# A change to a kernel

A Trainium2 kernel in Tile. Each change is traced through the code before it is run; then its result is given, and at the end why.

## The inputs

From the reference program:

~~~python
D_MODEL = 1024
BATCH = 1
SEQ = 1024
DEPTH = 2
N_A = DEPTH // 2
N_B = DEPTH - N_A
CHUNK = 128
D_GATE = D_MODEL
N_GROUPS = 8
GROUP_DIM = D_GATE // N_GROUPS
N_HEADS = 8
HEAD_DIM = 64
V_DIM = 2 * HEAD_DIM
QK_WIDTH = N_HEADS * 2 * HEAD_DIM
V_WIDTH = N_HEADS * V_DIM
Q_BLOCK = 128
D_FF = int(math.ceil(8 * D_MODEL / 3 / 256) * 256)
EPS = 1e-6
kernel_name = "yoco_gmlp_diffattn_alibi_swiglu"
_drawn_inputs = setup_inputs
def setup_inputs(seed: int = 0) -> dict:
    key = jax.random.key(seed)
    ks = jax.random.split(key, 20)
    f32 = jnp.float32
    def w(k, shape, fan_in):
        return jax.random.normal(k, shape, f32) * (fan_in ** -0.5)
    def gain(k, shape):
        return 1.0 + 0.05 * jax.random.normal(k, shape, f32)
    return {
        "x": jax.random.normal(ks[0], (BATCH, SEQ, D_MODEL), f32),
        "a_norm": gain(ks[1], (N_A, D_MODEL)),
        "a_w_in": w(ks[2], (N_A, D_MODEL, 2 * D_GATE), D_MODEL),
        "a_v_norm": gain(ks[3], (N_A, D_GATE)),
        "a_w_sp": w(ks[4], (N_A, N_GROUPS, CHUNK, CHUNK), CHUNK),
        "a_b_sp": 1.0 + 0.1 * jax.random.normal(ks[5], (N_A, N_GROUPS, CHUNK), f32),
        "a_w_out": w(ks[6], (N_A, D_GATE, D_MODEL), D_GATE),
        "ffn_norm": gain(ks[7], (DEPTH, D_MODEL)),
        "ffn_w_gu": w(ks[8], (DEPTH, D_MODEL, 2 * D_FF), D_MODEL),
        "ffn_w_down": w(ks[9], (DEPTH, D_FF, D_MODEL), D_FF),
        "kv_norm": gain(ks[10], (D_MODEL,)),
        "kv_w": w(ks[11], (D_MODEL, QK_WIDTH + V_WIDTH), D_MODEL),
        "b_norm": gain(ks[12], (N_B, D_MODEL)),
        "b_w_q": w(ks[13], (N_B, D_MODEL, QK_WIDTH), D_MODEL),
        "b_lambda": 0.1 * jax.random.normal(ks[14], (N_B, 4, HEAD_DIM), f32),
        "b_subln": gain(ks[15], (N_B, V_DIM)),
        "b_w_o": w(ks[16], (N_B, V_WIDTH, D_MODEL), V_WIDTH),
        "final_norm": gain(ks[17], (D_MODEL,)),
    }
def setup_inputs(seed=0):
    import zlib
    import numpy as np
    out = dict(_drawn_inputs(seed))
    spreads = {}
    factors = {'b_norm': 2.912}
    for name, (base, spread) in spreads.items():
        noise = np.random.default_rng([zlib.crc32(name.encode()), seed]).standard_normal(out[name].shape)
        drawn = base * np.exp(spread * noise) if base else spread * noise
        out[name] = __import__('jax').numpy.asarray(drawn.astype(out[name].dtype))
    for name, factor in factors.items():
        out[name] = (out[name] * factor).astype(out[name].dtype)
    return out
~~~

## The kernel

This version passes the check below. Parts that the changes do not touch are left out, as marked.

~~~python
import math
from contextlib import ExitStack, contextmanager
import concourse.bass as bass
import concourse.tile as tile
from concourse import mybir
from concourse.masks import make_identity
from concourse._compat import with_exitstack
F32 = mybir.dt.float32
F32R = mybir.dt.float32r
BF16 = mybir.dt.bfloat16
AF = mybir.ActivationFunctionType
ALU = mybir.AluOpType
PSUM = bass.MemoryType.PSUM
P = 128
D = 1024
S = 1024
KD = D // P
# ... lines 18 to 20 left out
H = 8
EPS = 1e-6
BIG = 3.0e38
# ... lines 24 to 26 left out
class Tensor:
# ... lines 28 to 33 left out
    def _keep(self, i):
        if self.kept is not None:
# ... lines 36 to 38 left out
    def note(store, name, i):
        store.setdefault(name, []).append(i.ins)
    @contextmanager
    def keep(self, store, name):
        before = self.kept
        if name:
            self.kept = store.setdefault(name, [])
        yield
        self.kept = before
    def order(self, store, names):
        line = [i for n in names for i in store[n]]
        info = mybir.DependencyInfo(mybir.DependencyClass.NoSync, mybir.DependencyReason.DATA)
        for a, b in zip(line, line[1:]):
            self.tc.add_manual_dep(b, a.name, info, reason="order of issue")
@with_exitstack
def trunk(ctx, tc, out, x, a_norm, w_z, w_u, gv, w_spT, b_sp, w_out, ffn_norm, w_gu, w_down,
          kv_norm, w_k, w_v, b_norm, w_q, b_lambda, b_subln, w_o, final_norm):
    nc = tc.nc
    V, A, G = nc.vector, nc.scalar, nc.gpsimd
    T = Tensor(tc, nc.tensor)
    def pool(stack, name, bufs=1, **kw):
        return stack.enter_context(tc.tile_pool(name=name, bufs=bufs, reuse_waits="tile", **kw))
    def right(stack, name, bufs=1):
        return pool(stack, name, bufs, side="right")
    const = ctx.enter_context(tc.tile_pool(name="const", bufs=1))
    right(ctx, "even").tile([P, 8], F32, name="even")
# ... lines 65 to 75 left out
    A.activation(junk[:, :1], mhalf, AF.Gelu_apprx_tanh)
# ... lines 77 to 84 left out
    def new_x(src=None):
        ts = [xs.tile([P, D], F32, name="x", tag="xs") for _ in range(NT)]
        ts = ts[4:] + ts[:4]
        for t in range(NT):
            if src is not None:
                nc.sync.dma_start(out=ts[t], in_=src[t])
        return ts
    def rstd_of(ss, scale, name):
        m = sm.tile([P, 1], F32, name=name + "_m", tag="s_m")
        V.tensor_scalar(m, ss, scale, EPS, ALU.mult, ALU.add)
# ... lines 95 to 99 left out
    class Norm:
        def __init__(self, c, acc, sq):
            self.c, self.n, self.acc, self.sq, self.parts = c, c.stop - c.start, acc, sq, []
        def add(self, x, last=False):
            part = self.acc if not self.parts else self.sq()
            A.activation(part, x[:, self.c], AF.Square)
# ... lines 106 to 109 left out
        def finish(self, col, row, name=None):
            nt = self.n // P
            with T.keep(line, name and name + ("col",)):
                for j in range(nt):
                    for i, p in enumerate(self.parts):
# ... lines 115 to 117 left out
            if name:
                T.note(line, name + ("mean",), i)
            r = sm.tile([P, 4], F32, name="nr4")
            marks["pow"] = G.tensor_tensor(r[:, :nt], m[:, :nt], mhalf.broadcast_to([P, nt]), op=ALU.pow).ins
            with T.keep(line, name and name + ("row",)):
                for j in range(nt):
                    T.transpose(row[:, j * P:j * P + P], r[:, j:j + 1].broadcast_to([P, P]), ident)
            return r
    def scale(x, c, row, gain=None):
        n = c.stop - c.start
        if gain is None:
            return V.tensor_tensor(x[:, c], x[:, c], row[:, :n], op=ALU.mult)
        return V.scalar_tensor_tensor(x[:, c], x[:, c], gain, row[:, :n], ALU.mult, ALU.mult)
    def split(hi, lo, src):
        A.copy(hi, src)
        return V.tensor_tensor(lo, src, hi.bitcast(F32), op=ALU.subtract)
    def new_hT(*pools):
        hi, lo = [], []
        for h in range(2):
            hp = pools[h % len(pools)]
            hi.append(hp.tile([P, KD, 512], F32R, name="hT_hi", tag="hT"))
            lo.append(hp.tile([P, KD, 512], F32R, name="hT_lo", tag="hT"))
        return hi, lo
    class Pieces:
        def __init__(self, raw_pool, raw_tag, w_pools, pattern):
            self.raw, self.raw_tag, self.w, self.pattern, self.n = raw_pool, raw_tag, w_pools, pattern, 0
        def __call__(self, ap, gain=None, raw=None, parts=1):
            if raw is None:
                raw = self.raw.tile([P, 1024], F32, name="raw", tag=self.raw_tag)
            for c in (slice(0, 512), slice(512, 1024)) if parts == 2 and gain is None else (slice(0, 1024),):
# ... lines 148 to 150 left out
            hi = p.tile([P, 1024], F32R, name="w_hi")
            lo = p.tile([P, 1024], F32R, name="w_lo")
            if gain is None:
                for i in range(parts):
                    c = slice(i * 1024 // parts, (i + 1) * 1024 // parts)
                    split(hi[:, c], lo[:, c], raw[:, c])
            elif gain.shape[1] == 2:
                for k in range(2):
                    c = slice(k * 512, k * 512 + 512)
                    A.activation(hi[:, c], raw[:, c], AF.Copy, scale=gain[:, k:k + 1])
                    i = V.scalar_tensor_tensor(lo[:, c], raw[:, c], gain[:, k:k + 1], hi[:, c].bitcast(F32), ALU.mult, ALU.subtract)
                    T.note(line, ("vlo", self.n), i)
            else:
                v = raw.rearrange("p (k c) -> p k c", c=P)
                G.tensor_tensor(v, v, gain.unsqueeze(2).broadcast_to([P, KD, P]), op=ALU.mult)
                for i in range(parts):
                    c = slice(i * 1024 // parts, (i + 1) * 1024 // parts)
                    split(hi[:, c], lo[:, c], raw[:, c])
            return hi, lo
    def mm3(ps, terms, name=None):
        n = len(terms)
        for i, ((ah, al), (bh, bl)) in enumerate(terms):
# ... lines 173 to 176 left out
    line = {}
    def proj_rows(mmp, hT, get_piece, ncb, post, name, skip=0):
        hi, lo = hT
        for cb in range(ncb):
            ws = [get_piece(cb, kp) for kp in range(4)]
            for t in range(0 if cb else skip, NT):
                h, c = t // 4, slice((t % 4) * P, (t % 4) * P + P)
                ps = mmp.tile([P, 512], F32, name="mm")
                terms = []
                for k in range(KD):
                    wh, wl = ws[k // 2]
                    cs = slice((k % 2) * 512, (k % 2) * 512 + 512)
                    terms.append(((hi[h][:, k, c], lo[h][:, k, c]), (wh[:, cs], wl[:, cs])))
                mm3(ps, terms, (name, cb, t))
                post(cb, t, ps)
    x_v = x.rearrange("(k p) s -> k p s", p=P)
    out_v = out.rearrange("(k p) s -> k p s", p=P)
    fgains = []
    xscr = [tc.dram_tile([NT, P, D], F32, name=f"xscr{i}") for i in range(4)]
    ascr = [tc.dram_tile([7, NF // 2, P, 512], F32, name=f"ascr{i}") for i in range(2)]
    vscr = tc.dram_tile([H, P, NT, 2 * P], F32R, name="vscr")
    oscr = tc.dram_tile([2, P, H, S], F32R, name="oscr")
    def ffn_up(entry, layer, ascr):
        with ExitStack() as st:
            xt = entry.xt
# ... lines 202 to 208 stand in the diff
            for n in ("B11", "B21", "T1", "T2", "B22", "T3", "T4"):
# ... lines 210 to 231 stand in the diff
                    names.insert(i, ("sum", 1, 1, m))
                T.order(line, names)
            else:
                T.order(line, [("outlo", 2, 0), ("sum", 0, 0, 0), ("sum", 0, 0, 1), ("outlo", 2, 1), ("sum", 0, 0, 2), ("sum", 0, 0, 3), ("outlo", 2, 2)])
                wl = lambda i: ("outlo", 6, i)
                sc = lambda k: ("scale", 0, 0, k)
                sm_ = lambda m: ("sum", 0, 1, m)
                b = lambda n, k: ("lo", 0, n, k)
# ... lines 240 to 253 stand in the diff
                A.copy(near, src)
                A.copy(w[:, 0], src)
                T.note(line, name, V.tensor_tensor(w[:, 1], near, w[:, 0].bitcast(F32), op=ALU.subtract))
                return w
            def multiply(ps, w, b, start, name):
                for k in range(4):
                    with T.keep(line, name + (k,)):
                        T.matmul(ps, w[:, 0, k], hi[b][:, k], start=start and k == 0, stop=False, skip_group_check=not start)
                        T.matmul(ps, w[:, 0, k], lo[b][:, k], start=False, stop=False, skip_group_check=not start)
                        T.matmul(ps, w[:, 1, k], hi[b][:, k], start=False, stop=k == 3, skip_group_check=not start)
            def snap(name, src, bufs=1):
                r = op.tile([P, 512], F32, name=name, bufs=bufs)
                A.copy(r, src)
                return r
            def sums(j, gu):
                raw = (raw1 if n_raw[0] % 2 else raw0).tile([P, 2, 2, 4, P], F32, name="graw")
                n_raw[0] += 1
                nc.sync.dma_start(out=raw.rearrange("p a b k c -> p (a b k c)"), in_=w_gu[layer, j, gu])
                a11, a12, a21, a22 = raw[:, 0, 0], raw[:, 0, 1], raw[:, 1, 0], raw[:, 1, 1]
                s4, s3, s2, s1 = (sp.tile([P, 4, P], F32, name=n) for n in ("S4", "S3", "S2", "S1"))
                T.note(line, ("S1", layer, j, gu), G.tensor_tensor(s1, a21, a22, op=ALU.add))
                T.note(line, ("S2", layer, j, gu), G.tensor_tensor(s2, s1, a11, op=ALU.subtract))
                T.note(line, ("S3", layer, j, gu), G.tensor_tensor(s3, a11, a21, op=ALU.subtract))
                return a11, a12, a22, s1, s2, s3, s4
            def sum4(j, gu, a12, s2, s4):
                T.note(line, ("S4", layer, j, gu), G.tensor_tensor(s4, a12, s2, op=ALU.subtract))
            def store(j, g, u, place=None):
                (G if j else V).tensor_tensor(g, g, u, op=ALU.mult)
                if place is not None:
                    nc.sync.dma_start(out=ascr[place, j], in_=g)
            def store_sums(j, a11, a12, a21, a22, room):
                s1, s2, s3, s4 = room
                for to, x, y, op_, place in ((s1, a12, a22, ALU.add, 1), (s2, s1, a11, ALU.subtract, 2), (s3, a11, a12, ALU.subtract, 4),
                                             (s4, a21, s2, ALU.subtract, 3)):
                    G.tensor_tensor(to, x, y, op=op_)
                    nc.sync.dma_start(out=ascr[place, j], in_=to)
            def unit(gu, res):
# ... lines 291 to 296 stand in the diff
                yield
# ... lines 298 to 315 stand in the diff
            SUMS = {}
            def finer(n):
                src = [xt[k + (4 if n == "B21" else 0)][:, h0] for k in range(4)]
                halves = lambda t: t.rearrange("p (k c) -> p k c", k=2)
                names = iter(("c211", "c121", "c210", "c211"))
                f, o = {}, {}
                def room(i):
                    f[i] = halves(xt[i][:, h1] if n == "B21" else op.tile([P, 512], F32, name=next(names)))
                def total(i, x, y):
                    for k in range(2):
                        T.note(line, ("f", layer, n), G.tensor_tensor(f[i][:, k], x(k), y(k), op=ALU.subtract))
                def parts(i):
                    t = xs.tile([P, 2, 2, 256], F32R, name="fine", tag="xs")
                    split(t[:, 0], t[:, 1], f[i])
                    o[i] = t[:, 0], t[:, 1]
                q0, q1 = slice(0, 256), slice(256, 512)
                for i in range(3):
                    room(i)
                total(0, lambda k: src[k][:, q1], lambda k: src[k][:, q0])
                total(2, lambda k: src[k + 2][:, q1], lambda k: src[k][:, q1])
                total(1, lambda k: src[k + 2][:, q1], lambda k: f[0][:, k])
                if n == "T4":
                    parts(0)
                room(3)
                total(3, lambda k: src[k + 2][:, q0], lambda k: f[1][:, k])
                for i in range(n == "T4", 4):
                    parts(i)
                q = lambda k, c: (hi[n][:, k, c], lo[n][:, k, c])
                SUMS[n] = {1: q(slice(0, 2), q0), 2: q(slice(2, 4), q0), 3: q(slice(2, 4), q1), 5: o[0], 6: o[1], 7: o[2], 4: o[3]}
            class Finer:
                def __init__(self, j, n, ag, au, ends):
# ... lines 347 to 349 left out
                    a11, a12, a21, a22 = (t[:, i:i + 2] for t in (ag, au) for i in (0, 2))
                    self.s1 = ps["s1"].tile([P, 2, P], F32, name="s1")
                    G.tensor_tensor(self.s1, a21, a22, op=ALU.add)
                    w = weight(ag, ("w", layer, j, n, 1))
                    self.w = {1: w[:, :, 0:2], 2: w[:, :, 2:4]}
                    G.tensor_tensor(a21, a11, a21, op=ALU.subtract)
                    G.tensor_tensor(a11, self.s1, a11, op=ALU.subtract)
                    G.tensor_tensor(a12, a12, a11, op=ALU.subtract)
                def weights(self, i):
                    if i == 5:
                        self.w[5] = weight(self.s1, ("w", layer, self.j, self.n, 5))
# ... lines 361 to 363 left out
                def mul(self, i):
                    ps, start = self.ps[i], i == 1 or i == 2 and self.n == "B21"
# ... lines 366 to 372 left out
            def pair(j):
                c0, c1 = slice(0, 256), slice(256, 512)
                A_ = [sums(j, gu) for gu in range(2)]
                Z, X = ([mmp[i].tile([P, 512], F32, name="mm") for _ in range(n)] for i, n in ((0, 1), (2, 2)))
                W = mmp[0].tile([P, 2, 256], F32, name="mm")
                Z.append(mmp[0].tile([P, 512], F32, name="mm"))
                def product(ps, src, b, gu, start):
                    multiply(ps, weight(src, ("w", layer, j, gu, b)), b, start, (layer, j, gu, b))
# ... lines 381 to 383 left out
                product(X[0], a11g, "B11", 0, True)
                c11g = snap("c110", X[0], 2)
                product(Z[0], s1g, "T1", 0, True)
                c22g = snap("c220", Z[0])
                sum4(j, 0, a12g, s2g, s4g)
                product(X[0], s2g, "T2", 0, False)
                c12g = snap("c120", X[0])
                product(X[1], a11u, "B11", 1, True)
                c11u = snap("c111", X[1])
                product(X[0], s3g, "T3", 0, False)
                add(c22g, X[0])
                product(Z[0], s4g, "B22", 0, False)
                add(c12g, Z[0])
                product(Z[1], s1u, "T1", 1, True)
                c22u = snap("c221", Z[1])
                sum4(j, 1, a12u, s2u, s4u)
                if j == 1:
                    finer("B21")
                    finer("T4")
                fa = Finer(j, "B21", a12g, a12u, (W[:, 0], W[:, 1]))
                add(c11g[:, c0], fa.mul(1))
                add(c11g[:, c0], fa.mul(2))
                fb = Finer(j, "T4", a22g, a22u, (X[0][:, c0], X[1][:, c0]))
                x = fb.mul(1)
                fb.mul(2)
                c21g = snap("c210", X[0])
                add(c21g[:, c0], x)
                product(X[1], s2u, "T2", 1, False)
                c12u = snap("c121", X[1])
                c21u = op.tile([P, 512], F32, name="c211")
                if j == 1:
                    names = [("d", layer, "T4", 3), ("f", layer, "B21")] + [(s, layer, 1, 0) for s in ("S1", "S2", "S3")]
                    T.order(line, names + [("S1", layer, 1, 1), ("S4", layer, 1, 0), ("f", layer, "T4")])
                for f, cg, cu in ((fa, c11g, c11u), (fb, c21g, c21u)):
                    f.weights(5)
                    z = f.mul(5)
                    if f is fa:
                        add(cu[:, c1], z)
                    else:
                        A.copy(cu[:, c1], z)
# ... lines 424 to 427 left out
                for c in (c11g, c21g, c22g, c12g):
                    A.activation(c, c, AF.Silu)
                product(X[1], s3u, "T3", 1, False)
                add(c22u, X[1])
                for f, cg, cu in ((fa, c11g, c11u), (fb, c21g, c21u)):
                    f.weights(7)
                    x = f.mul(7)
                    if f is fa:
                        both = cu.rearrange("p (i c) -> p i c", i=2)
                        V.tensor_tensor(both, both, x.unsqueeze(1).broadcast_to([P, 2, 256]), op=ALU.add)
                    else:
                        A.copy(cu[:, c0], x)
                        add(cu[:, c1], x)
                    x = f.mul(4)
                    if f is fa:
                        add(cu[:, c0], x)
                add(c21u, X[1])
                store(j, c11g, c11u, 0)
                store(j, c22g, c22u, 6)
                store(j, c21g, c21u, 5)
                product(Z[1], s4u, "B22", 1, False)
                add(c12u, Z[1])
                store(j, c12g, c12u)
                store_sums(j, c11g, c12g, c21g, c22g, (c22u, c12u, c11u, c21u))
# ... lines 452 to 458 stand in the diff
                    names += [(layer, 0, gu, b, k) for k in range(4)]
# ... lines 460 to 485 stand in the diff
            for c in (c11, c22, c12):
                A.activation(c, c, AF.Silu)
            c21 = op.tile([P, 512], F32, name="c210")
            A.activation(c21, X, AF.Silu)
            store(0, c11, d11, 0)
            store(0, c22, d22, 6)
            store(0, c12, d12)
            store(0, c21, X1, 5)
            d21 = op.tile([P, 512], F32, name="c211")
            store_sums(0, c11, c12, c21, c22, (d22, d12, d11, d21))
            for j in range(1, NF // 2):
                pair(j)
    class Steps:
        def __init__(self, half, *parts):
            self.at, self.tiles = [], []
            for pool, name, n in parts:
                t = pool.tile([P, n, 512], F32, name=name, tag=name)
                self.at += [(t, i) for i in range(n)]
            assert len(self.at) == half
        def __getitem__(self, i):
            t, k = self.at[i]
            return t[:, k]
        def load(self, src, cuts):
            i = 0
            for n in cuts:
                t, k = self.at[i]
                assert self.at[i + n - 1] == (t, k + n - 1)
                r = nc.sync.dma_start(out=t[:, k:k + n], in_=src(i, i + n).rearrange("n p c -> p n c"))
                i += n
                yield r
    def ffn_down(layer, ascr, xscr, ending):
        half = NF // 2
        with ExitStack() as st:
            def home(side, name, floats=None, bufs=1):
                p = side(st, f"d{name}{layer}", bufs)
                if floats is not None:
                    p.tile([P, floats], F32, name="pad")
                return p
            if layer:
# ... lines 525 to 527 left out
                w2_p, a0_p = home(pool, "w2"), home(pool, "a0")
                ca_p, cw_p = home(pool, "ca", bufs=3), home(pool, "cw", bufs=3)
                w2b_p, a0b_p = home(pool, "w2b"), home(pool, "a0b")
                a1_p, w4_p = home(right, "a1"), home(right, "w4")
            else:
                w2_p, a0_p, w2b_p, a0b_p = (home(pool, n) for n in ("w2", "a0", "w2b", "a0b"))
# ... lines 534 to 536 left out
                np_, a1_p = home(right, "dn", bufs=2), home(right, "a1")
                home(right, "epad", 2048)
                cw_p, ca_p = home(right, "cw", bufs=3), home(right, "ca", bufs=3)
            W2 = Steps(half, (w2_p, "w2", 5), (w2b_p, "w2b", 6))
            A0 = Steps(half, (a0_p, "a0", 5), (a0b_p, "a0b", 6))
            A1, W3, W4 = (Steps(half, (p, n, half)) for p, n in ((a1_p, "a1"), (w3_p, "w3"), (w4_p, "w4")))
            psp = [[pool(st, f"dps{i}{m}{layer}", 1, space=PSUM) for m in range(4)] for i in range(2)]
# ... lines 544 to 547 left out
            def load(to, src, cuts=(5, 3, 3)):
                return list(to.load(src, cuts))[-1]
            def split(p, src, name, o=None):
                o = p.tile([P, 2, 512], F32R, name="cut") if o is None else o
                A.copy(o[:, 0], src)
                T.note(line, name + ("lo",), V.tensor_tensor(o[:, 1], src, o[:, 0].bitcast(F32), op=ALU.subtract))
                return o
            def operands(acts, ws, name, keep=()):
                return [(split(ca_p, acts[i], name, *keep[2 * i:2 * i + 1]), split(cw_p, ws[i], name, *keep[2 * i + 1:2 * i + 2]))
                        for i in range(half)]
            def multiply(ps, ops, start, c=slice(0, 512), whole=None, name=None):
                n = len(ops)
                whole = n if whole is None else whole
                order = [(i, m) for i in range(whole) for m in range(4)] + [(i, m) for m in range(4) for i in range(whole, n)]
                for at, (i, m) in enumerate(order):
# ... lines 563 to 568 left out
            def product(ps, acts, ws, start, name, then=None, whole=None):
                name = ("product", layer, name)
                ops = operands(acts, ws, name)
                if then is not None:
                    to, x, y = then
                    for i in range(half):
                        s = V.tensor_tensor(to[i], x[i], y[i], op=ALU.subtract)
                        T.order({0: [line[name + ("lo",)][2 * i + 1], s.ins]}, [0])
                multiply(ps, ops, start, whole=whole, name=name)
            def add(ps, half, cb, c=slice(0, 512), after=None, name=None):
                for m in range(4):
                    d = xt[cb * 4 + m][:, half * 512 + c.start:half * 512 + c.stop]
                    i = V.tensor_tensor(d, d, ps[m][:, c], op=ALU.add)
                    if name:
                        T.note(line, ("add", layer, name, m), i)
# ... lines 584 to 590 left out
            with tc.issue_after(load(W4, weight(1, 1)).ins):
                xt = new_x(xscr)
            X = four(psp[0])
            product(X, A0, W2, True, 0, (W2, W3, W2))
            load(A0, act(2))
            add(X, 0, 0)
            Z = four(psp[1])
            product(Z, A1, W2, True, 1, (W2, W4, W2))
            load(A1, act(3))
            add(Z, 1, 1)
            product(X, A0, W2, False, 2, (W3, W4, W3))
            load(A0, act(5))
            add(X, 0, 1)
            product(Z, A1, W4, False, 3)
            load(W4, weight(1, 0))
            load(A1, act(4))
            end = ending(xt, np_, psp[1], a1_p)
            note = lambda half, q=None: lambda k: end.add(half, k, q)
            add(Z, 0, 1, after=note(0), name=3)
            Y = four(psp[1])
            product(Y, A0, W4, True, 4, (W4, W4, W2))
            T.order({0: line["add", layer, 3, 0] + line["product", layer, 4, "lo"][2:3]}, [0])
            add(Y, 0, 0, after=note(0))
            end.finish(0)
            product(X, A1, W3, False, 5, whole=half - 2)
            load(A1, act(6))
            add(X, 1, 1, after=note(1), name=5)
            keep = []
            if layer:
                for p, name, n in ((w2_p, "w2", 2), (w2b_p, "w2b", 3), (a0_p, "a0", 2), (a0b_p, "a0b", 3), (w3_p, "w3", 5), (more_p, "more", 1)):
# ... lines 621 to 623 left out
            T.order({0: line["add", layer, 5, 0] + line["operands", layer, "lo"][2 + 2 * layer:3 + 2 * layer]}, [0])
# ... lines 625 to 628 left out
            end.scale(0)
            for q, c in enumerate(end.cols):
                multiply(X, ops, False, c, 0 if q else half - 3, ("down", layer, q))
                add(X, 1, 0, c, note(1, q), ("last", q))
                if q:
                    end.scale(q)
                end.finish(1 + q)
            end.scale(len(end.cols))
            if layer:
# ... lines 638 to 645 left out
                T.order(line, names)
                T.order(line, [("operands", 1, "lo")] + adds(0) + adds(1))
                first = line["dscale", 1]
                T.order({0: line["acc", 1, 1, 2] + first[:2] + line["down", 1, 2, "mean"] + first[2:] + line["dscale", 2]}, [0])
            return xt
    class Ending:
        def __init__(self, xt, pool, psum, place, layer, cols, spill=None, gain=None):
            self.xt, self.psum, self.place, self.layer, self.cols, self.spill, self.gain = xt, psum, place, layer, cols, spill, gain
# ... lines 654 to 662 left out
        def add(self, half, k, q=None):
            norms = self.norms[1:] if half else self.norms[:1]
            for j in range(len(norms)) if q is None else [q]:
                n = norms[j]
                if self.spill is not None:
                    marks["spill"] = nc.sync.dma_start(out=self.spill[k, :, n.c], in_=self.xt[k][:, n.c]).ins
                last = half and (k == 3 or len(self.cols) > 1 and k < 4)
                i = n.add(self.xt[k], "part" if k == 3 and q and q == len(self.cols) - 1 else last)
                if half and i:
                    T.note(line, ("acc", self.layer, j, k), i)
            if half == 0 and k == 3:
                marks["first"] = marks.get("spill")
        def finish(self, i):
            banks = (1, 2) if i == 1 and self.spill is None else (0, 3)
            cp, self.rows[i] = (self.psum[b].tile([P, 512], F32, name="dn", tag="d") for b in banks)
            self.norms[i].finish(cp, self.rows[i], ("down", self.layer, i))
        def pregain(self, i, ks):
            for k in ks:
                x = self.xt[k][:, self.norms[i].c]
                A.activation(x, x, AF.Copy, scale=self.gain[:, k:k + 1])
        def scale(self, i):
            c, row = self.norms[i].c, self.rows[i]
            n = c.stop - c.start
            own = () if i else range(NT)
            if self.spill is None and i:
                own = (6, 7)
            if own:
                near = self.sq() if self.spill is not None else self.pool.tile([P, 512], F32, name="near", bufs=1)
                A.copy(near[:, :n], row[:, :n])
            y = self.y[i - 1][:, :, :n] if self.gain is not None and i else None
            for k in range(NT):
                x = self.xt[k][:, c]
                to = x if y is None else y[:, k]
                if k in own:
                    T.note(line, ("gscale", self.layer, i, k), G.tensor_tensor(to, x, near[:, :n], op=ALU.mult))
                elif self.gain is None:
                    V.tensor_tensor(to, x, row[:, :n], op=ALU.mult)
                else:
                    T.note(line, ("dscale", i), V.scalar_tensor_tensor(to, x, self.gain[:, k:k + 1], row[:, :n], ALU.mult, ALU.mult))
                if self.spill is None:
                    if y is None:
                        nc.sync.dma_start(out=out_v[k, :, c], in_=to)
                    elif k % 2:
                        nc.sync.dma_start(out=out_v[k - 1:k + 1, :, c].rearrange("k p s -> p k s"), in_=y[:, k - 1:k + 1])
    class Entry:
        def __init__(self, layer, xt, norms, spill, col, row):
            self.layer, self.xt, self.norms, self.spill, self.col, self.row = layer, xt, norms, spill, col, row
            self.n, self.rows, self.names = [0, 0], {}, []
        def post(self, h, m, ps):
            x = self.xt[m]
            T.note(line, ("sum", self.layer, h, m), V.tensor_tensor(x[:, HALF[h]], x[:, HALF[h]], ps, op=ALU.add))
# ... lines 714 to 716 left out
            if self.n[h] == KD:
                T.note(line, ("acc", self.layer, h), i)
        def finish(self, h):
            self.rows[h] = self.row(h)
            self.norms[h].finish(self.col(h), self.rows[h], (f"x{self.layer}", h))
        def scale(self, k, h):
            T.note(line, ("scale", self.layer, h, k), scale(self.xt[k], HALF[h], self.rows[h], fgains[self.layer][:, k:k + 1]))
            return self.xt[k][:, HALF[h]]
    first = ExitStack()
    with ExitStack() as front:
        hp = [right(front, f"hT{h}", 2) for h in (1, 0)][::-1]
        rowp = pool(first, "row0", 2, space=PSUM)
        mmp = pool(front, "mm0", 4, space=PSUM)
        scp = pool(front, "sc0", 1, space=PSUM)
# ... lines 731 to 739 left out
        xt = new_x()
        def load_x(k, h):
            nc.sync.dma_start(out=xt[k][:, HALF[h]], in_=x_v[k, :, HALF[h]])
        def split_x(k, h):
            A.activation(hT[0][h][:, k], xt[k][:, HALF[h]], AF.Copy, scale=ag[:, k:k + 1])
            V.scalar_tensor_tensor(hT[1][h][:, k], xt[k][:, HALF[h]], ag[:, k:k + 1], hT[0][h][:, k].bitcast(F32), ALU.mult, ALU.subtract)
        warm = scp.tile([P, 4, 2, P], F32, name="sc")
# ... lines 747 to 758 left out
        for k in range(KD):
            norms[0].add(xt[k])
        rz, rrow = [], gp.tile([P, S], F32, name="rrow")
        def rows_of(h):
            c, r = (rowp.tile([P, 512], F32, name="row") for _ in range(2))
            rz.append(norms[h].finish(c, r))
            A.copy(rrow[:, HALF[h]], r)
        rows_of(0)
        for k in range(KD):
            load_x(k, 1)
            split_x(k, 1)
            norms[1].add(xt[k])
# ... lines 771 to 779 left out
        sp = gp.tile([P, H, 2, P], F32R, name="sp")
        split(sp[:, :, 0], sp[:, :, 1], wsp_raw.rearrange("p (g c) -> p g c", c=P))
        z = [zp.tile([P, 4, D], F32, name="z") for _ in range(2)]
        def spatial(h):
            for g in range(H):
# ... lines 785 to 787 left out
                split(vh, vl, z[h][:, :, gs])
                ps = scp.tile([P, 4, 2, P], F32, name="sc")
                for j in range(4):
                    T.matmul(ps[:, j], vh[:, j], sp[:, g], start=True, stop=False)
                    T.matmul(ps[:, j], vl[:, j], sp[:, g], start=False, stop=True)
# ... lines 793 to 795 left out
        def post_z(cb, t, ps):
            h, cs = t // 4, slice(cb * 512, cb * 512 + 512)
            zt = z[h][:, t % 4]
            A.activation(zt[:, cs], ps, AF.Gelu_apprx_tanh, scale=rz[h][:, t % 4:t % 4 + 1])
            if cb:
# ... lines 801 to 806 left out
                V.tensor_scalar(zt, zt, mv[:, 0:1], r, ALU.subtract, ALU.mult)
# ... lines 808 to 822 left out
        def both_halves(w, act, post):
            order = (4, 5, 6, 7, 0, 1, 2, 3)
            kept = {}
            for h in range(2):
                for n, m in enumerate(order if not h else (3, 2, 1, 0, 7, 6, 5, 4)):
# ... lines 828 to 834 left out
        def post_u(h, g, ps):
# ... lines 836 to 838 left out
            A.activation(u, u, AF.Gelu_apprx_tanh)
            G.tensor_tensor(z[h][:, :, gs], z[h][:, :, gs], u.rearrange("p (j c) -> p j c", c=P), op=ALU.mult)
        both_halves(w_u, hT, post_u)
        A.activation(junk[:, :1], z[1][:, 0, S - P:S - P + 1], AF.Silu)
# ... lines 843 to 850 left out
        tr = lambda h: rowp.tile([P, 512], F32, name="row")
        to_ffn = Entry(0, xt, norms, xscr[0], tr, tr)
# ... lines 853 to 857 left out
        def operands(name, left, right_):
            ops = []
            for i in range(4):
                o = [wp.tile([P, 2, 512], F32R, name=n) for n in ("w_hi", "w_lo")]
                for t, src in zip(o, (left[i], right_[i])):
                    T.note(line, ("outlo", name, i), split(tokens(t[:, 0]), tokens(t[:, 1]), src))
                ops.append(o)
            return ops
        def product(ps, ops, start, name, whole=4):
            order = [(i, m) for i in range(whole) for m in range(4)] + [(i, m) for m in range(4) for i in range(whole, 4)]
            for at, (i, m) in enumerate(order):
                act, wt = ops[i]
                ms = slice(m * P, m * P + P)
                with T.keep(line, ("out", name, at // 4)):
                    T.matmul(ps[m], wt[:, 0, ms], act[:, 0], start=start and i == 0, stop=False, skip_group_check=not start)
                    T.matmul(ps[m], wt[:, 0, ms], act[:, 1], start=False, stop=False, skip_group_check=not start)
                    T.matmul(ps[m], wt[:, 1, ms], act[:, 0], start=False, stop=i == 3, skip_group_check=not start)
        def four():
            s = scp.tile([P, 2, 512], F32, name="sc")
            r = [rowp.tile([P, 512], F32, name="row") for _ in range(2)]
            return r[0], s[:, 0], s[:, 1], r[1]
        def part(ps, h, cb):
            for m in range(4):
                x = xt[4 * cb + m][:, HALF[h]]
# ... lines 882 to 885 left out
        def combine(engine, to, x, y, op=ALU.subtract, after=None):
            for i in range(4):
                o = engine.tensor_tensor(to[i], x[i], y[i], op=op)
                if engine is G:
                    T.note(line, "outsum", o)
                if after is not None:
                    T.order({0: line["outlo", after, i][-1:] + [o.ins]}, [0])
        X = [mmp.tile([P, 512], F32, name="mm") for _ in range(4)]
        product(X, operands(0, a[0], b[0]), True, 0)
        ops = operands(1, a[2], b[2])
        part(X, 0, 0)
        Y = four()
        product(Y, ops, True, 1, 2)
# ... lines 899 to 902 left out
        whole(Y, 0, 0)
        Z = four()
        product(Z, ops, True, 2)
        combine(V, a[0], a4, a[0], after=2)
        combine(V, b[0], b[3], b4, after=2)
        ops = operands(3, a[0], b[0])
        part(Z, 1, 1)
        product(X, ops, False, 3)
# ... lines 911 to 914 left out
        product(Z, ops, False, 4, 2)
        combine(G, b[3], b[2], b[0])
        T.order(line, ["outsum"])
        ops = operands(5, a[1], b[1])
        whole(Z, 0, 1)
        to_ffn.finish(0)
        product(X, ops, False, 5, 2)
        ops = operands(6, a[3], b[3])
        whole(X, 1, 1)
        product(X, ops, False, 6, 2)
# ... lines 925 to 927 left out
        for i, n in enumerate(("col", "row")):
            names.insert(names.index(("out", 5, 1 + i)) + 1, ("x0", 0, n))
# ... lines 930 to 932 left out
    xt = ffn_down(0, ascr[0], xscr[0], lambda *a: Ending(*a, 0, [slice(0, 512)], spill=xscr[1]))
    second = ExitStack()
    po_p = pool(second, "po", 1, space=PSUM)
    with ExitStack() as mid:
        hp = (pool(mid, "hTa", 2), right(mid, "hTb", 2))
        wq_p = right(mid, "wqk", 4)
        kvg = col(kv_norm, KD, "kvg")
        bg = col(b_norm, KD, "bg")
        with ExitStack() as att:
            mmp = pool(att, "mm1", 2, space=PSUM)
            trp = pool(att, "tr1", 2, space=PSUM)
            scp = pool(att, "sc1", 3, space=PSUM)
            xn = new_hT(*hp)
            with ExitStack() as st:
                wva = pool(st, "wva", 4)
                rawp = pool(st, "rawv", 2)
                piece = Pieces(rawp, "raw", [wva, pool(st, "wvb", 2)], (0, 0, 0, 0, 1, 1))
# ... lines 950 to 978 left out
            for j in range(2):
                V.tensor_tensor_reduce(out=lam4[:, 256:320], in0=lam4[:, j * 128:j * 128 + 64], in1=lam4[:, j * 128 + 64:j * 128 + 128],
                                       scale=1.0, scalar=0.0, op0=ALU.mult, op1=ALU.add, accum_out=ls[:, j:j + 1])
# ... lines 982 to 1026 left out
            def get_w(h, kind):
                if h < H and (h, kind) not in weights:
                    src, g = ((w_k, kvg), (w_q, bg))[kind]
# ... lines 1030 to 1048 left out
            class Block:
# ... lines 1050 to 1055 left out
                        Block.shared[h, self.half] = (op.tile([P, 4, P], F32, name="on"), sm.tile([P, 4], F32, name="s0"),
                                                      sm.tile([P, 4], F32, name="so"))
                    self.on4, self.s0, self.so = Block.shared[h, self.half]
                def scores(self, m):
                    K, _, Q = heads[self.h]
# ... lines 1061 to 1069 left out
                    if m == 0:
                        self.s1 = sm.tile([P, 1], F32, name="s1", tag="s_s1")
# ... lines 1072 to 1077 left out
                    for a, b in cuts:
                        n = max(b - a, 256)
                        ps = scp.tile([P, 512], F32, name="sc")
# ... lines 1081 to 1083 left out
                        V.tensor_tensor_reduce(out=Em[:, a:b], in0=ps[:, :b - a], in1=bias[:, S - L + a:S - L + b],
                                               scale=-1.0, scalar=BIG if nm is None else nm,
# ... lines 1086 to 1234 left out
            xt = new_x()
# ... lines 1236 to 1307 left out
~~~

## The check

Each version is built for the chip and then run in the instruction-level simulator with its race detector on. The run must end, and the outputs must be finite and agree with the reference within bounds. A version can fail by a data race, a semaphore race, a deadlock, NaN or inf, wrong values, a read of memory that it has not written, or a refusal by the build. The simulator fills memory that was never written with NaN and refuses most reads of bytes that still belong to an earlier tile. Tile gives a tile its slot at its first write; tiles of one tag take their slots in the order in which the code first writes them, while other ready work may be reordered; a deadlock over slots is found when the kernel is built.

## Change 1, to the kernel above

~~~diff
--- before.py
+++ after.py
@@ -202,7 +202,7 @@
             order = (("B11", "T1", "T2", "T3", "B22", "S", "w1", "s1"), ("s", "T4", "B21", "raw0", "raw1"))
             if layer:
                 order = (("w1", "raw1", "raw0", "B11", "T1", "T2", "T3", "B21", "S"), ("T4", "s", "B22", "w2", "s1"))
-            ps = {n: (pool, right)[side](st, f"g{n}{layer}", {"w1": 4, "w2": 2}.get(n, 1)) for side in range(2) for n in order[side]}
+            ps = {n: (pool, right)[side](st, f"g{n}{layer}", {"w1": 5 if layer else 6, "w2": 2}.get(n, 1)) for side in range(2) for n in order[side]}
             w1, op, sp, raw1, raw0 = (ps[n] for n in ("w1", "s", "S", "raw1", "raw0"))
             mmp = [pool(st, f"gmm{n}{layer}", 2, space=PSUM) for n in "ZYX"]
             hi, lo = {}, {}
@@ -210,22 +210,31 @@
                 p = ps[n]
                 hi[n] = p.tile([P, 4, 512], F32R, name=n + "h")
                 lo[n] = p.tile([P, 4, 512], F32R, name=n + "l")
-            def put(n, k, src):
-                T.note(line, ("lo", layer, n, k), split(hi[n][:, k], lo[n][:, k], src))
+            def put(n, k, src, near=None):
+                if near is not None:
+                    A.copy(near, src)
+                A.copy(hi[n][:, k], src)
+                src = src if near is None else near
+                T.note(line, ("lo", layer, n, k), V.tensor_tensor(lo[n][:, k], src, hi[n][:, k].bitcast(F32), op=ALU.subtract))
             h0, h1 = HALF
             def difference(name, to, a, b):
                 T.note(line, ("d", layer) + name, (V if name == ("T2", 3) else G).tensor_tensor(to, a, b, op=ALU.subtract))
                 return to
             sources = {
-                "B11": lambda k: entry.scale(k, 0), "B21": lambda k: entry.scale(k + 4, 0), "B22": lambda k: xt[k + 4][:, h1],
+                "B11": lambda k: entry.scale(k, 0), "B21": lambda k: entry.scale(k + 4, 0), "B22": lambda k: entry.scale(k + 4, 1),
                 "T1": lambda k: difference(("T1", k), xt[k][:, h0], entry.scale(k, 1), xt[k][:, h0]),
-                "T2": lambda k: difference(("T2", k), xt[k][:, h0], entry.scale(k + 4, 1), xt[k][:, h0]),
+                "T2": lambda k: difference(("T2", k), xt[k][:, h0], xt[k + 4][:, h1], xt[k][:, h0]),
                 "T3": lambda k: difference(("T3", k), xt[k][:, h1], xt[k + 4][:, h1], xt[k][:, h1]),
                 "T4": lambda k: difference(("T4", k), xt[k][:, h0], xt[k + 4][:, h0], xt[k][:, h0])}
+            n_raw, n_stage = [0], [0]
+            spare = pool(st, "spare", 1, space=PSUM) if layer else None
+            def stage():
+                n_stage[0] += 1
+                return spare.tile([P, 512], F32, name="near") if layer and n_stage[0] % 2 else entry.row(0)
             with tc.high_priority(offset=AHEAD):
-                for n in ("B11", "B21", "T1", "T2"):
+                for n in ("B11", "B21", "B22", "T1", "T2"):
                     for k in range(4):
-                        put(n, k, sources[n](k))
+                        put(n, k, sources[n](k), stage() if n[0] == "T" else None)
             if layer:
                 names = [("scale", 1, 0, k) for k in range(KD)] + [("lo", 1, n, k) for n in ("B11", "B21") for k in range(4)]
                 for i, m in zip((3, 7, 11, 14, 17), range(3, KD)):
@@ -240,14 +249,9 @@
                 T.order(line, [wl(0), wl(1), sm_(4), sm_(5), sc(0), sm_(6), sc(1), sm_(7), sc(2), sc(3), wl(2), wl(3), sc(4), sc(5),
                                b("B11", 0), b("B11", 1), sm_(0), sc(6), b("B11", 2), sm_(1), sc(7), b("B11", 3), sm_(2),
                                b("B21", 0), sm_(3), b("B21", 1), ("acc", 0, 1), b("B21", 2), b("B21", 3)])
-            n_raw, n_stage = [0], [0]
-            spare = pool(st, "spare", 1, space=PSUM) if layer else None
-            def stage():
-                n_stage[0] += 1
-                return spare.tile([P, 512], F32, name="near") if layer and n_stage[0] % 2 else entry.row(0)
             def weight(src, name):
                 w = (ps["w2"] if layer and name[-1] == "B22" else w1).tile([P, 2, *src.shape[1:]], F32R, name="wg")
-                if name[1] == layer and name[2] == 0:
+                if name[1] == layer and name[2] == 0 and name[-1] not in ("T3", "T4"):
                     T.note(line, name, split(w[:, 0], w[:, 1], src))
                     return w
                 near = stage().rearrange("p (k c) -> p k c", c=P)[:, :src.shape[1]]
@@ -291,6 +295,7 @@
                 def product(ps, src, b, start):
                     multiply(ps, weight(src, ("w", layer, 0, gu, b)), b, start, (layer, 0, gu, b))
                 a11, a12, a22, s1, s2, s3, s4 = sums(0, gu)
+                sum4(0, gu, a12, s2, s4)
                 Z, Y, X = (p.tile([P, 512], F32, name="mm") for p in mmp)
                 product(X, a11, "B11", True)
                 c11 = snap(f"c11{gu}", X, 2 - gu)
@@ -298,18 +303,18 @@
                 product(Y, a12, "B21", True)
                 T.note(line, ("c11", layer, 0, gu), V.tensor_tensor(c11, c11, Y, op=ALU.add))
                 yield
+                product(Y, s4, "B22", True)
+                c12 = snap(f"c12{gu}", Y)
+                yield
                 product(Z, s1, "T1", True)
                 c22 = snap(f"c22{gu}", Z)
-                sum4(0, gu, a12, s2, s4)
+                T.note(line, ("c12", layer, 0, gu), V.tensor_tensor(c12, c12, Z, op=ALU.add))
                 yield
                 product(X, s2, "T2", False)
-                c12 = snap(f"c12{gu}", X)
+                V.tensor_tensor(c12, c12, X, op=ALU.add)
                 yield
                 product(X, s3, "T3", False)
                 V.tensor_tensor(c22, c22, X, op=ALU.add)
-                yield
-                product(Z, s4, "B22", False)
-                V.tensor_tensor(c12, c12, Z, op=ALU.add)
                 yield
                 product(X, a22, "T4", False)
                 res += [c11, c12, X, c22]
@@ -452,7 +457,7 @@
             g, u = [], []
             first = [unit(0, g), unit(1, u)]
             names = entry.names
-            for b in ("B11", "B21", "T1", "T2"):
+            for b in ("B11", "B21", "B22", "T1", "T2"):
                 for gu in range(2):
                     with tc.high_priority(offset=2 * AHEAD):
                         next(first[gu])
@@ -460,26 +465,23 @@
             for n, at in zip(("col", "row"), ((1, "B11", 0), (1, "B11", 2)) if layer else ((1, "B11", 1), (1, "B11", 3))):
                 names.insert(names.index((layer, 0, *at)) + 1, (f"x{layer}", 1, n))
             T.order(line, names)
-            for n in ("T3", "B22", "T4"):
+            for n in ("T3", "T4"):
                 for k in range(4):
-                    put(n, k, sources[n](k))
+                    put(n, k, sources[n](k), stage())
                 for gu in range(2):
                     next(first[gu], None)
-            names = [("scale", layer, 1, k) for k in range(4)] + [("w", layer, 0, 0, "T1")]
-            for k in range(4):
-                names += [("lo", layer, "T1", k), ("scale", layer, 1, k + 4)]
-            names.insert(-1, ("w", layer, 0, 1, "T1"))
-            names += [("w", layer, 0, 0, "T2"), ("lo", layer, "T2", 0), ("d", layer, "T2", 3), ("lo", layer, "T2", 1)]
-            names += [("c11", layer, 0, 0), ("lo", layer, "T2", 2), ("lo", layer, "T2", 3)]
-            names += [("w", layer, 0, 1, "T2"), ("c11", layer, 0, 1)]
-            for n in ("T3", "B22", "T4"):
-                names += [("w", layer, 0, 0, n)] + [("lo", layer, n, k) for k in range(4)] + [("w", layer, 0, 1, n)]
+            sc, lo_, w = (lambda k: ("scale", layer, 1, k)), (lambda n, k: ("lo", layer, n, k)), (lambda n, gu: ("w", layer, 0, gu, n))
+            names = [w("B22", 0), sc(4), sc(5), lo_("B22", 0), sc(6), lo_("B22", 1), sc(7), lo_("B22", 2), sc(0), lo_("B22", 3), sc(1), w("B22", 1),
+                     sc(2), sc(3), ("c11", layer, 0, 0), w("T1", 0)] + [lo_("T1", k) for k in range(4)]
+            names += [("c11", layer, 0, 1), w("T1", 1), w("T2", 0)] + [lo_("T2", k) for k in range(3)] + [("d", layer, "T2", 3), lo_("T2", 3)]
+            names += [("c12", layer, 0, 0), w("T2", 1), ("c12", layer, 0, 1)]
+            for n in ("T3", "T4"):
+                names += [lo_(n, k) for k in range(4)] + [w(n, 0), w(n, 1)]
             T.order(line, names)
-            names = [("d", layer, "T1", k) for k in range(4)]
-            names += [("S1", layer, 0, 1)]
-            names += [("d", layer, "T2", k) for k in range(3)] + [("S2", layer, 0, 1)]
-            names += [("d", layer, "T3", k) for k in range(4)] + [("S3", layer, 0, 1), ("S4", layer, 0, 1)]
-            T.order(line, names + [("d", layer, "T4", k) for k in range(4)])
+            names = [("S1", layer, 0, 1), ("S2", layer, 0, 1), ("S4", layer, 0, 0), ("S4", layer, 0, 1)]
+            names += [("d", layer, "T1", k) for k in range(4)] + [("d", layer, "T2", k) for k in range(3)]
+            names += [("S3", layer, 0, 1)] + [("d", layer, n, k) for n in ("T3", "T4") for k in range(4)]
+            T.order(line, names)
             if not layer:
                 T.order({0: line["outsum"][:12] + line["S1", 0, 0, 0]}, [0])
             (c11, c12, X, c22), (d11, d12, X1, d22) = g, u
~~~

### Trace

1. The hunks in order.
- Pool depth: `"w1": 4` becomes `5 if layer else 6`. Each w1 slot holds `[P, 2, 4, P]` F32R, 4096 bytes per partition, so layer 0 grows by 8 KiB and layer 1 by 4 KiB.
- `put` gains `near`: a copy of src to a staging tile, then hi from src, and lo from near minus hi.
- `sources`: B22 now scales `xt[k+4][:, h1]`; T2 reads it already scaled.
- `n_raw`, `n_stage`, `spare`, `stage` move up, and the first loop now includes B22 with staging for T1 and T2.
- `weight`: layer unit 0 with T3 or T4 now takes the staged path.
- `unit`: B22 is third, started in Y with start=True; c12 is now snapped from Y, then Z and X are added.
- Driver: five leading names; T3 and T4 trail; two order lists are rewritten.

2. Algebra of c12. Before: X after T2 holds B11·a11 + T2·s2, and Z after B22 holds T1·s1 + B22·s4; c12 is their sum. Now c12 = B22·s4 (Y) + T1·s1 (Z) + X after T2. The terms are the same. c22 is snapped from Z (T1 only), then X after T3 is added: X = B11+T2+T3, plus T1. Before, c22 was snapped from Z after T1 and X was added after T3, which agrees. X ends with T4 as before.

3. Does Z lose anything? Z formerly had B22 accumulated at start=False. Now only T1 with start=True is written to Z, and Y gets B21 with start=True, then B22 with start=True. Y is read by the c11 add before the B22 product in program order, so the write waits for that read. B22's `start and k == 0` clears the bits for the bank; per the Trainium skill's PSUM page, `first_mm` clears the whole bank on the written quadrants, and Y is a [P,512] F32 tile, exactly one bank. Nothing else lives there.

4. Generator steps. Old yields: B11, B21, T1, T2 high priority, then T3, B22, T4. New unit: B11, yield, B21, yield, B22, yield, T1, yield, T2, yield, T3, yield, T4. Each product falls in the `next` of its name: five in the leading loop, two trailing with `next(..., None)`. The last next runs T4 and `res +=`, then ends. `put("T3")` precedes its product, likewise T4.

5. B22 data. `entry.scale(k + 4, 1)` multiplies xt[4..7] h1 in place and returns it; then put copies it. T1's `entry.scale(k, 1)` handles xt[0..3] h1. T2's difference reads `xt[k+4][:, h1]` already scaled by B22's loop. T3 reads both halves scaled. Each piece is scaled exactly once. entry.rows[1] must exist; `entry.finish(1)` lies in an undisplayed or unchanged line, and formerly T1's put needed it in the same place before the loop, so B22 being after B21 in the same loop gets it.

6. `n_raw`, `spare`, and `stage` are defined before first use in `put`. In layer 0 `stage()` gives `entry.row(0)`, a [P,512] F32 PSUM tile (`tr` from rowp), shape equal to src `xt[k][:, h0]` [P,512]. In `put`, `A.copy(near, src)` writes PSUM from ScalarE at 4 bytes, legal. `V.tensor_tensor(lo, near, hi)` has one PSUM input, which respects the one-PSUM-input rule. The difference runs on G (on V for T2's k = 3) with SBUF operands, legal.

7. Is the staging race-free with the row tile? `entry.rows[1]` is a tile from the same row pool, live until the last `scale(…,1)`. Layer 0 has rowp at 2 bufs, tag row. Program order: the leading loop emits B11, B21, B22 scales, then T1 k=0: scale(0,1) is evaluated inside `sources[n](k)`, before `stage()` in argument order. The first T1 stage at k=0 takes a slot while rows[1] still has scales for k=1,2,3 to come.

8. Does that deadlock? In layer 0, entry.finish(1) takes two "row" tiles, col then row. Slots: col in s0 and rows[1] in s1, say. Col is released after the mean is read. stage #1 takes s0 (after col). Stage #2 (T1 k=1) needs s1 or s0 again: allocation from free slots waits for whichever is released. s0 frees when lo T1 0 is done. rows[1] is released after scale(3,1), which does not depend on the stages themselves apart from order edges. The order list places sc(0), sc(1), w("B22",1), sc(2), sc(3), c11, w T1 and then lo T1. So all scales precede all lo T1 on VectorE.

9. Strictly by that order: stage 2 written by A.copy needs a slot; if rows[1] is released after sc(3), either slot comes free without any cycle. A.copy near 0 does not block sc(3), since sc is on V and reads only row, x and the gain. T1's difference depends on sc(k). No wait of sc on a stage.

10. VectorE order against weight allocations. `w("B22",0)` leads: s4 for gu 0, S4 order list on G: S1(0,1), S2(0,1), S4(0,0), S4(0,1), then d T1. S4(0,0) needs s2 of gu 0, available. `sums` of gu 1 is emitted before; S3(0,1) comes after d T2: sums emits S3 but nothing earlier needs it. d T1 waits on sc(0..3), of which sc(2) and sc(3) are on V after w B22 1, which needs S4(0,1), already earlier on G. d T2 0..2 writes `xt[k][:, h0]` after the T1 put reads it (near and hi, both ACT copies), fine. T2,3 is on V after lo T2 2.

11. w1 first-write order. Emission of wg tiles: B11 g,u; B21 g,u; B22 g,u; T1; T2; T3; T4. In layer 1 B22 weights go to w2 (2 slots), others to w1. The V order: w B22 0, B22 1, T1 0, T1 1, T2 0, T2 1, T3 0, T3 1: consistent. For T2 0 with c11(0,1) earlier: c11 needs the B21 product of u, whose weights came earlier. With 6 slots in layer 0: B11 2, B21 2, B22 2; T1 0 reuses B11 0's slot after its product.

12. PE order: names from entry.names plus `(layer,0,gu,b,k)` for b over the five, and the x{layer} row insertions at (1,"B11"...) remain. B22 products in Y need the c11 add released: c11(0,0) is on V after sc(3), lo B22 all precede. PE: B21 g → c11 g on V. V order up to c11 needs, of these weights, w B22 0 and w B22 1, whose tile slots (5, 6) are unused in layer 0. c12(0,0) add needs Z T1 and snap from Y: on V after lo T2 3 and d T2 3. Lo T2 needs d T2, from G (from V for k = 3), no PE. T2 0's weight slot frees after B11/B21 products. Closed.

13. Staged T3/T4 weights: near = stage(), row slots recycled in emission order. Emission: put T3 stages (4), then weight T3 g,u stages, T3 products. V order: lo T3 0..3, w T3 0, w T3 1: agrees. The weight path notes `line, name` once, so `w(n,0)` resolves. T4 matches. In layer 0, pair(j) stages follow.

14. Lookup keys: ("c12", layer, 0, gu) is noted in unit; ("S4", layer, 0, 0/1) in sum4; ("lo",…,"B22",k) in put; ("d", layer, "T2", 3) keeps its V engine. The scale notes hold (layer,1,k). `xt[...]` B22 in layer 1's pair uses hi/lo B22, unchanged.

15. Space: layer 0 gains 8 KiB; the total cannot be formed from the lines printed. PSUM: spare is merely moved in code, yet now the pool opens before the first loop rather than after, with no pool between. Same banks.

16. c12 names: `snap(f"c12{gu}", Y)` is earlier, one buffer; `c11` has 2-gu. op tiles c120 is first written before c220 now; later pair(j) order is by tag, unaffected.

17. Forecast: the riskiest new access is the staging tile sharing the row pool with rows[1]; it closes because every `sc` precedes every staged lo on VectorE. The rewritten order lists are acyclic on the printed lines. What remains open is the 8 KiB growth and hidden lines of Entry names. A pass is expected.

Verdict before the run: it passes the check (chance of passing: 75 in 100).

### Result

The version deadlocked.

~~~text
DeadlockException: Deadlock detected!
Tile graw_2822 (needed by I-2823, InstDMACopy from kernel.py::275) is waiting for a slot of tag 'graw' (without tag= or offset=, a tile's tag is its name) of pool 'graw00' (bufs=1); all of that tag's slots are held by graw_2497.
Tile graw_2831 (needed by I-2832, InstDMACopy from kernel.py::275) is waiting for a slot of tag 'graw' (without tag= or offset=, a tile's tag is its name) of pool 'graw10' (bufs=1); all of that tag's slots are held by graw_2527.
Tile S1_2532 (needed by I-2533, InstTensorTensor from kernel.py::278) is waiting for a slot of tag 'S1' (without tag= or offset=, a tile's tag is its name) of pool 'gS0' (bufs=1); all of that tag's slots are held by S1_2502.
If the tiles on a line above must be live at the same time, raise bufs= for their tag or give some of them another tag.
  line 1306, in kernel: with tile.TileContext(nc, schedule_with_timeline_sim=True) as tc:
~~~

## Trying a fix

`S1_2532` is unit 1's `s1`; it waits for `S1_2502` of unit 0, last read by the T1 weight. The new GPSIMD list puts `("S1", layer, 0, 1)` and `("S2", layer, 0, 1)` before S4. VectorE places `w("B22", 0)` and `w("B22", 1)`, which need both S4 tiles, before `w("T1", 0)`. S1 and S2 have one slot each, so both lists close a cycle; the two `graw` waits follow. Moving S4 alone cannot help, because unit 1's S4 needs its S1 and S2 while unit 0's are live. A repair that keeps both B22 weights ahead of T1's needs room: `s1` can overwrite `a21`, with S3 rebuilt as `a22 - s2`, and S1's bytes become a second S2 slot. The same slip hits S3: listed before `d` T3, it waits for unit 0's T3 weight, staged behind T3's pieces. It belongs after them.

~~~diff
--- before.py
+++ after.py
@@ -275,8 +275,9 @@
                 nc.sync.dma_start(out=raw.rearrange("p a b k c -> p (a b k c)"), in_=w_gu[layer, j, gu])
                 a11, a12, a21, a22 = raw[:, 0, 0], raw[:, 0, 1], raw[:, 1, 0], raw[:, 1, 1]
-                s4, s3, s2, s1 = (sp.tile([P, 4, P], F32, name=n) for n in ("S4", "S3", "S2", "S1"))
+                s4, s3, s2 = (sp.tile([P, 4, P], F32, name=n, bufs=2 if n == "S2" else 1) for n in ("S4", "S3", "S2"))
+                s1 = a21
                 T.note(line, ("S1", layer, j, gu), G.tensor_tensor(s1, a21, a22, op=ALU.add))
                 T.note(line, ("S2", layer, j, gu), G.tensor_tensor(s2, s1, a11, op=ALU.subtract))
-                T.note(line, ("S3", layer, j, gu), G.tensor_tensor(s3, a11, a21, op=ALU.subtract))
+                T.note(line, ("S3", layer, j, gu), G.tensor_tensor(s3, a22, s2, op=ALU.subtract))
                 return a11, a12, a22, s1, s2, s3, s4
             def sum4(j, gu, a12, s2, s4):
@@ -481,5 +482,5 @@
             names = [("S1", layer, 0, 1), ("S2", layer, 0, 1), ("S4", layer, 0, 0), ("S4", layer, 0, 1)]
             names += [("d", layer, "T1", k) for k in range(4)] + [("d", layer, "T2", k) for k in range(3)]
-            names += [("S3", layer, 0, 1)] + [("d", layer, n, k) for n in ("T3", "T4") for k in range(4)]
+            names += [("d", layer, "T3", k) for k in range(4)] + [("S3", layer, 0, 1)] + [("d", layer, "T4", k) for k in range(4)]
             T.order(line, names)
             if not layer:
~~~

Unit 1's S1 needs no slot, its S2 takes the second one, and its S4 waits only for `w("B22", 0)`. S3 then follows the T3 differences. The S pool still holds four 2 KiB slots, so the patch adds no space. `a22 - s2` equals `a11 - a21` apart from rounding. The risks are the change's own 8 KiB in layer 0, a further wait in unprinted lines, and the staging tiles that share the row pool. Chance of passing: 72 in 100.

The patched version passed the check.

The run confirms that the patched orders can be built and pass the check; the patched version was not run on a chip. It cures the cycle through S1, S2 and S4. The S3 move was not run alone, so that second cycle rests on the code. Given up: S3's independence of S2, and its place before the T3 differences. The forecast's "its S4 waits only for `w("B22", 0)`" is false: it also reads unit 1's S2.

## Why change 1 failed

The rule comes from the message and the code: the next tile of a one-slot tag cannot be first written until the earlier tile's last reader is done, and `T.order` makes each listed instruction follow the one before it. A wait for a slot therefore counts as an edge beside those of the lists.

Before the change, `w("T1", 0)` followed only four scales, and `S1(0,1)` followed the T1 differences. S3 was safe too: its slot waits for `w("T3", 0)`, and `S3(0,1)` stood after the T3 differences in the GPSIMD list, so that wait held none of them back.

On a chip. The build stops while the instructions are being ordered, so no program exists and nothing reaches a chip.

The trace in hindsight. Step 10 went wrong. It said "`sums` of gu 1 is emitted before", and it treated `S4(0,1)` as settled because it is "already earlier on G". Read as before `S4(0,0)`, the first is untrue: `sum4` now follows `sums` inside each unit, so `S4(0,0)` is emitted before the `sums` of unit 1. The step assumed that the first entry of the GPSIMD list could run, and never asked for its slot. Its remark that nothing earlier needs S3 looked at readers only, not at what S3's own slot waits for.

Step 9's "without any cycle" fails as well: `sc(3)` stands behind both B22 weights on VectorE, so in this version it is never reached. Step 11 counted slots for the `wg` tiles and not for the sums that feed them. Step 12's "Closed" is false too: `c11` of unit 0 stands behind both B22 weights on VectorE. Step 17's "acyclic on the printed lines" is false for the same reason. Step 15's open 8 KiB played no part in the reported result, and the patched version passed with that growth kept.

To carry over. When a change reorders hand-written order lists, take every tile whose first write must wait for a slot of its tag, and follow the release of the tile that holds the slot through the lists of all engines involved.
